# A change to a kernel

A Trainium2 kernel in raw Bass. Each change is traced through the code before it is run; then its result is given, and at the end why.

## The inputs

From the reference program:

~~~python
D_MODEL = 2048
BATCH = 1
SEQ = 256
DEPTH = 1
MIX_WIDTH = D_MODEL
DN_WIDTH = MIX_WIDTH // 2
DN_HEAD_DIM = 128
DN_HEADS = DN_WIDTH // DN_HEAD_DIM
POOL_WIDTH = MIX_WIDTH - DN_WIDTH
POOL_WINDOWS = (2, 4, 8, 16)
POOL_GROUPS = len(POOL_WINDOWS)
POOL_GROUP_DIM = POOL_WIDTH // POOL_GROUPS
SHORT_CONV = 4
CHUNK = 64
D_FF = 5632
FFN_CONV = 3
EPS = 1e-6
IN_WIDTH = 4 * DN_WIDTH + 2 * DN_HEADS + POOL_WIDTH
kernel_name = "hybrid_gdn_pool_convffn"
_drawn_inputs = setup_inputs
def setup_inputs(seed: int = 0) -> dict:
    key = jax.random.key(seed)
    ks = jax.random.split(key, 17)
    nrm = lambda k, shape, s: jax.random.normal(k, shape, dtype=jnp.float32) * s
    L = DEPTH
    dt = jnp.exp(jax.random.uniform(ks[5], (L, DN_HEADS), minval=math.log(1e-3), maxval=math.log(0.1)))
    return {
        "x": nrm(ks[0], (BATCH, SEQ, D_MODEL), 1.0),
        "norm1_w": 1.0 + nrm(ks[1], (L, D_MODEL), 0.02),
        "w_in": nrm(ks[2], (L, D_MODEL, IN_WIDTH), D_MODEL ** -0.5),
        "conv_qkv_w": nrm(ks[3], (L, SHORT_CONV, 3 * DN_WIDTH), SHORT_CONV ** -0.5),
        "a_log": jnp.log(jax.random.uniform(ks[4], (L, DN_HEADS), minval=1.0, maxval=16.0)),
        "dt_bias": dt + jnp.log(-jnp.expm1(-dt)),
        "out_norm_w": 1.0 + nrm(ks[6], (L, DN_HEAD_DIM), 0.02),
        "pool_w": nrm(ks[7], (L, POOL_GROUPS, POOL_GROUP_DIM, POOL_GROUP_DIM), POOL_GROUP_DIM ** -0.5),
        "pool_scale": 1.0 + nrm(ks[8], (L, POOL_WIDTH), 0.02),
        "w_out": nrm(ks[9], (L, MIX_WIDTH, D_MODEL), MIX_WIDTH ** -0.5),
        "norm2_w": 1.0 + nrm(ks[10], (L, D_MODEL), 0.02),
        "w_up": nrm(ks[11], (L, D_MODEL, 2 * D_FF), D_MODEL ** -0.5),
        "conv_ffn_w": nrm(ks[12], (L, FFN_CONV, 2 * D_FF), FFN_CONV ** -0.5),
        "conv_ffn_b": nrm(ks[13], (L, 2 * D_FF), 0.01),
        "w_down": nrm(ks[14], (L, D_FF, D_MODEL), D_FF ** -0.5),
        "final_norm_w": 1.0 + nrm(ks[15], (D_MODEL,), 0.02),
    }
def setup_inputs(seed=0):
    import zlib
    import numpy as np
    out = dict(_drawn_inputs(seed))
    spreads = {}
    factors = {'norm1_w': 3.317,
     'out_norm_w': 24.589,
     'pool_scale': 20.493,
     'norm2_w': 13.902,
     'conv_ffn_b': 27.463,
     'final_norm_w': 7.525}
    for name, (base, spread) in spreads.items():
        noise = np.random.default_rng([zlib.crc32(name.encode()), seed]).standard_normal(out[name].shape)
        drawn = base * np.exp(spread * noise) if base else spread * noise
        out[name] = __import__('jax').numpy.asarray(drawn.astype(out[name].dtype))
    for name, factor in factors.items():
        out[name] = (out[name] * factor).astype(out[name].dtype)
    return out
~~~

## The kernel

This version passes the check below. Parts that the changes do not touch are left out, as marked.

~~~python
from contextlib import ExitStack
import concourse.bass as bass
from concourse import mybir
F32 = mybir.dt.float32
F32R = mybir.dt.float32r
ALU = mybir.AluOpType
ACT = mybir.ActivationFunctionType
P = 128
EPS = 1e-6
PAD = 3
LEVELS = (2, 4, 8, 16, 32)
WINDOWS = (2, 4, 8, 16)
C_NM = 0
C_CAUSAL = C_NM + 6 * P
C_EYE2 = C_CAUSAL + 64
C_TRI = C_EYE2 + 64
C_HALF = C_TRI + P
C_BLOCK = C_HALF + 64
C_COUNT = C_HALF + 2 * P
C_IDENT = C_COUNT + 64
C_ONES = C_IDENT + P
C_ALL = C_ONES + P
# ... lines 23 to 42 left out
def hybrid_layer(nc, x, norm1_w, w_in, conv_qkv_w, a_log, dt_bias, out_norm_w, pool_w, pool_scale,
                 w_out, norm2_w, w_up, conv_ffn_w, conv_ffn_b, w_down, final_norm_w, table, out):
    SEQ, D = x.shape[1], x.shape[2]
    HEADS = a_log.shape[1]
    DN = HEADS * P
    FF = w_down.shape[1]
    KD = D // P
    KF = FF // P
    TT = SEQ // P
    PAIRS, CHUNKS = HEADS // 2, SEQ // 64
    J = PAIRS * CHUNKS
    QSCALE = float(P) ** -0.5
    assert (SEQ, D, HEADS, FF) == (256, 2048, 8, 5632)
    OUT_B, UP_B, DOWN_B = 10, 14, 36
    DOWN_U, DOWN_T = 4 * DOWN_B, 4 * DOWN_B
    DOWN_STEPS = KF // 4
    PASSES = KD // 4
    IN_COLS = [512 * i for i in range(6)] + [4 * DN + 2 * HEADS + 512 * i for i in range(2)] \
# ... lines 61 to 65 left out
    with ctx:
        def sb(name, shape, dt=F32, where=ctx):
            return where.enter_context(nc.sbuf_tensor(name, shape, dt))
        def sem(name):
            return ctx.enter_context(nc.semaphore(name))
        ps = ctx.enter_context(nc.psum_tensor("ps", [P, 8, 512], F32))
# ... lines 72 to 107 left out
        vb, kg, ktail = LT, Tm, X_
# ... lines 109 to 113 left out
        S = dt_s[:, :].rearrange("p (h n) -> p h n", n=P)
# ... lines 115 to 120 left out
        W = qkv[:, 1].rearrange("p h n -> p (h n)").rearrange("p (j h c) -> p j h c", j=J, h=2)
# ... lines 122 to 126 left out
        def gcol(i, n=16):
            return gates[:, 16 * i:16 * i + n]
        g_in, g_beta, g_g = gates[:, 0:32], gcol(2), gcol(3)
        g_t1, g_t2, g_sum, g_eg, g_kt, g_nbeg = gcol(4), gcol(5), gcol(6, 64), gcol(10), gcol(11), gcol(12)
# ... lines 131 to 137 left out
        def col(n):
            return cols[:, n:n + 1]
        def over(ap, n):
            return ap.unsqueeze(2).to_broadcast([ap.shape[0], ap.shape[1], n])
        def times(ap, n):
            return ap.unsqueeze(1).to_broadcast([ap.shape[0], n, ap.shape[1]])
        def js(p):
            return slice(CHUNKS * p, CHUNKS * p + CHUNKS)
        def hs(p):
            return slice(2 * p, 2 * p + 2)
        def pbank(p, n):
            return ps[:, 4 + p, :].rearrange("p (c n) -> p c n", n=n)
        HALF = (slice(0, 64), slice(64, 128))
# ... lines 151 to 169 left out
        x_turned, x_copied_act, x_copied_dve = sem("x_turned"), sem("x_copied_act"), sem("x_copied_dve")
# ... lines 171 to 175 left out
        gate_chain, minus_abs, gate_exp, gate_log, log_decay = sem("gate_chain"), sem("minus_abs"), sem("gate_exp"), sem("gate_log"), sem("log_decay")
        decay_sums, decay_summed, decay_exps, gates_ready = sem("decay_sums"), sem("decay_summed"), sem("decay_exps"), sem("gates_ready")
        diag_ready = sem("diag_ready")
        qk_sq, qk_sum, qk_root, qk_inv, norm_cols = (sem(n) for n in ("qk_sq", "qk_sum", "qk_root", "qk_inv", "norm_cols"))
        decay_rows, decay_diff, decay_bound, decay_exp, decay_ready, beta_decay, q_row, q_decay = (
            sem(n) for n in ("decay_rows", "decay_diff", "decay_bound", "decay_exp", "decay_ready", "beta_decay", "q_row", "q_decay"))
        kq, lt_ready, qkt_ready, qg_rows, qg_ready = (sem(n) for n in ("kq", "lt_ready", "qkt_ready", "qg_rows", "qg_ready"))
        tt_part, tt_first, t_turned, t_first = sem("tt_part"), sem("tt_first"), sem("t_turned"), sem("t_first")
        l_masked, lx, lx_copied, tlt, t_joined, t_back, tt_copied = (
            sem(n) for n in ("l_masked", "lx", "lx_copied", "tlt", "t_joined", "t_back", "tt_copied"))
        k_tok, k_scaled, v_tok, v_scaled, w_prod, w_copied = (
            sem(n) for n in ("k_tok", "k_scaled", "v_tok", "v_scaled", "w_prod", "w_copied"))
        v_prod, v_copied, so_prod, s_ready, o_copied = (sem(n) for n in ("v_prod", "v_copied", "so_prod", "s_ready", "o_copied"))
        o_sq, o_sum, o_root, o_inv, o_diag, o_row, o_normed, o_gated, o_hi, o_lo = (
            sem(n) for n in ("o_sq", "o_sum", "o_root", "o_inv", "o_diag", "o_row", "o_normed", "o_gated", "o_hi", "o_lo"))
        pool_chain, pooled, pool_prod, pool_out, pool_hi, pool_lo = (
            sem(n) for n in ("pool_chain", "pooled", "pool_prod", "pool_out", "pool_hi", "pool_lo"))
        scaled = sem("scaled")
        y_weighted, y_turned, stored = sem("y_weighted"), sem("y_turned"), sem("stored")
        y_kept = [sem("y_kept_act"), sem("y_kept_dve")]
        y_scaled = [sem("y_scaled_act"), sem("y_scaled_dve")]
        def halves(t, slot, h, k=4):
            n = 1024 // k
            return t[:, slot, :].rearrange("p (k n) -> p k n", k=k)[:, :, n * h:n * h + n]
        SCHEDULE = {4: ("decay_rows", 0), 7: ("q_row", 0), 9: ("kq", 0), 12: ("qg_rows", 0), 13: ("first", 0)}
        for l in range(len(LEVELS)):
            SCHEDULE[15 + 3 * l], SCHEDULE[16 + 3 * l] = ("lx", l), ("join", l)
            if l < len(LEVELS) - 1:
                SCHEDULE[17 + 3 * l] = ("turn", l)
        SCHEDULE.update({29: ("k_tok", 0), 33: ("v_tok", 0), 36: ("w", 0)})
        for c in range(CHUNKS):
            SCHEDULE[38 + 3 * c], SCHEDULE[39 + 3 * c] = ("values", c), ("outputs", c)
        SCHEDULE.update({49: ("mixer", 0), 51: ("o_sums", 0), 53: ("mix_split", 0), 55: ("o_rows", 0), 57: ("mix_split", 1)})
        QUARTERS = 64
        def pass_bank(d):
            return 4 if d % 2 == 0 else 0
        def y_piece(g, t):
            return xT[:, 4 * g + 2 * t:4 * g + 2 * t + 2, :].rearrange("p a n -> p (a n)")
        PIECES = [(0, 1, 1), (0, 0, 0), (1, 0, 1), (1, 1, 1), (2, 0, 0), (2, 1, 1), (3, 0, 0), (3, 1, 1)]
        block = ctx.enter_context(nc.Block())
        @block.sync
        def _(sp):
# ... lines 218 to 222 left out
            def load(u, slot, src, k, first=False):
                if not first:
                    sp.wait_ge(lo_split, 2 * (u - 1))
                sp.dma_start(raw[:, slot, :].rearrange("p (k n) -> p k n", k=k),
                             src.rearrange("(k p) n -> p k n", p=P)).then_inc(raw_loaded[slot], 16)
            def load_block(b, w, c0, order=(0, 1, 2, 3)):
                for i, r in enumerate(order):
                    load(4 * b + i, i % 2, w[512 * r:512 * r + 512, bass.ds(c0, 512)], 4)
# ... lines 231 to 265 left out
        def _(pool):
# ... lines 267 to 274 left out
            pool.wait_ge(decay_summed, 1)
            pool.tensor_tensor(diag_g, times(cst[:, C_EYE2:C_EYE2 + 64], J), over(g_cum, 64), ALU.mult).then_inc(diag_ready, 1)
            pool.wait_ge(norm_cols, 1)
            pool.wait_ge(qk_sum, 1)
            pool.tensor_tensor(diag_b, times(cst[:, C_EYE2:C_EYE2 + 64], J), over(g_brk, 64), ALU.mult).then_inc(diag_ready, 1)
            pool.tensor_tensor(qkt[:, :, :], times(cst[:, C_CAUSAL:C_CAUSAL + 64], J), over(g_rk, 64), ALU.mult).then_inc(diag_ready, 1)
            pool.wait_ge(norm_cols, 2)
            pool.tensor_tensor(diag_q, times(cst[:, C_EYE2:C_EYE2 + 64], J), over(g_qs, 64), ALU.mult).then_inc(diag_ready, 1)
            pool.wait_ge(norm_cols, 3)
            pool.tensor_tensor(diag_eq, times(cst[:, C_EYE2:C_EYE2 + 64], J), over(g_eq, 64), ALU.mult).then_inc(diag_ready, 1)
            pool.wait_ge(qg_rows, PAIRS)
            for l in range(len(LEVELS)):
# ... lines 287 to 320 left out
        def _(act_e):
            a = act_e
            def copy(o, i):
                return a.activation(o, i, ACT.Copy)
# ... lines 325 to 328 left out
            def hi_half(u, use, slot, h, k=4):
                if h == 0:
                    a.wait_ge(raw_loaded[slot], 16 * (use + 1))
                if not (isinstance(u, int) and u < 2):
                    a.wait_ge(slabs, 4 * (u - 2) + 2 * (h + 1))
                copy(halves(w_hi, slot, h, k), halves(raw, slot, h, k)).then_inc(hi_split, 1)
            def hi(b, i, k=4):
                for h in range(2):
                    hi_half(4 * b + i, 2 * b + i // 2, i % 2, h, k)
            def post_copy(t, slab, free=None, bank=0, n=None):
                for f in range(4):
                    a.wait_ge(slabs, slab + f + 1)
                    if free is not None:
                        a.wait_ge(free[0], free[1] + f)
                    copy(yb[:, f, :], ps[:, bank + f, 256:512]).then_inc(copied, 1)
                    if n is not None:
                        a.wait_ge(residual, n + f + 1)
                        a.activation(yb[:, f, :], xT[:, n - KD + f, :], ACT.Square).then_inc(squared, 1)
            def post_tap(ready, t, weight, bias):
                for f in range(4):
                    a.wait_ge(ready, t + f + 1)
                    a.activation(yb[:, f, :], ub[:, f, PAD:], ACT.Identity, scale=cols[:, bass.ds(weight + f, 1)],
                                 bias=0.0 if bias is None else cols[:, bass.ds(bias + f, 1)]).then_inc(tapped, 1)
            def post_square(t, n):
                for f in range(4):
                    a.wait_ge(residual, n + f + 1)
                    a.activation(yb[:, f, :], xT[:, bass.ds(t + f, 1), :].rearrange("p a n -> p (a n)"), ACT.Square).then_inc(squared, 1)
            def split_hi(group, g, n):
                a.wait_ge(normed, n + 4 * g + 4)
                copy(act[:, 4 * g:4 * g + 4, 0:SEQ], group).then_inc(act_hi, 1)
            for t in range(TT):
                a.wait_ge(x_loaded[t], 16)
                if t:
                    a.wait_ge(x_squared, t)
                a.activation(sqx, xtok[:, t, :], ACT.Square, accum_out=sq_acc[:, t:t + 1]).then_inc(x_squared, 1)
            a.wait_ge(x_squared, 2)
            a.wait_ge(filled, 1)
            a.activation(sq_acc[:, :], sq_acc[:, :], ACT.Sqrt, scale=1.0 / D, bias=eps[:, 0:1]).then_inc(x_root, 1)
            def copy_x(i):
                a.wait_ge(x_turned, i + 3)
                copy(xT[:, 2 * i:2 * i + 2, :], ps[:, i, :].rearrange("p (t n) -> p t n", n=SEQ)).then_inc(x_copied_act, 1)
            hi(0, 0)
            split_hi(h32[:, 0:4, :], 0, 0)
            copy_x(3)
            copy_x(4)
            copy_x(5)
            hi(0, 1)
            split_hi(h32[:, 4:8, :], 1, 0)
            hi(0, 2)
            split_hi(h32[:, 8:12, :], 2, 0)
            hi(0, 3)
            split_hi(h32[:, 12:16, :], 3, 0)
            def logits_act():
                a.wait_ge(logits, 1)
                copy(lg, ps[0:16, 4, 0:SEQ]).then_inc(logits_copied, 1)
                a.wait_ge(logits_copied, 1)
                for d in range(2):
                    last = copy(lgd[:, :, d, :], lg.rearrange("p (c n) -> p c n", n=64))
                last.then_inc(logits_twice, 1)
            def gates_act():
                a.wait_ge(par_loaded, 16 * 8)
                a.activation(al8, al8, ACT.Exp).then_inc(gate_exp, 1)
                a.wait_ge(minus_abs, 1)
                a.activation(g_t1, g_in[:, 0:16], ACT.Exp, scale=-1.0).then_inc(gate_exp, 1)
                a.activation(g_t2, g_t2, ACT.Exp).then_inc(gate_exp, 1)
                a.wait_ge(gate_exp, 3)
                a.activation(g_t2, g_t2, ACT.Ln, bias=1.0).then_inc(gate_log, 1)
            def qkv_silu(pair, f):
                a.activation(by_problem[:, bass.ds(pair, 1), :, f % 2, :].rearrange("p a c n -> p (a c) n"),
                             yb[:, f, :].rearrange("p (c n) -> p c n", n=64), ACT.Silu).then_inc(silu_done, 1)
            def norms_act():
                a.wait_ge(silu_done, 16)
                for d, k in ((sq_q, 0), (sq_k, 1)):
                    a.activation(d, qkv[:, k].rearrange("p h n -> p (h n)"), ACT.Square).then_inc(qk_sq, 1)
                a.wait_ge(decay_summed, 1)
                a.activation(g_eg, g_cum, ACT.Exp).then_inc(decay_exps, 1)
                a.activation(g_kt, g_kt, ACT.Exp).then_inc(decay_exps, 1)
                a.activation(g_sum[:, 32:64], g_sum[:, 32:64], ACT.Exp).then_inc(decay_exps, 1)
            def act_qkv_block(i, gates=False, norms=False):
                hi(i, 0)
                if gates:
                    logits_act()
                post_copy(4 * i - 4, 16 * i - 4)
                hi(i, 1)
                post_tap(evacuated, 4 * i - 4, QW + 72 + 4 * i - 4, None)
                if gates:
                    gates_act()
                if norms:
                    norms_act()
                hi(i, 2)
                for f in range(4):
                    a.wait_ge(convolved, 4 * i - 4 + f + 1)
                    qkv_silu(2 * i - 2 + f // 2, f)
                hi(i, 3)
# ... lines 423 to 426 left out
            def late_half(c):
                hi_half(24 + c // 2, 12 + c // 4, (c // 2) % 2, c % 2)
# ... lines 429 to 433 left out
            def act_step(step, k):
                for p in range(PAIRS):
                    n = PAIRS * k + p
                    if step == "decay_rows":
                        a.wait_ge(decay_bound, p + 1)
                        a.activation(decay[:, js(p), :], decay[:, js(p), :], ACT.Exp).then_inc(decay_exp, 1)
                    elif step == "first":
                        a.wait_ge(t_turned, p + 1)
                        copy(Tm[:, js(p), :], pbank(p, P)).then_inc(t_first, 1)
                    elif step == "lx":
                        a.wait_ge(lx, n + 1)
                        copy(X_[:, js(p), :], pbank(p, P)).then_inc(lx_copied, 1)
                    elif step == "turn":
                        a.wait_ge(t_back, n + 1)
                        copy(TT_[:, js(p), :], pbank(p, P)).then_inc(tt_copied, 1)
                    elif step == "w":
                        a.wait_ge(w_prod, p + 1)
                        copy(W[:, js(p)].rearrange("p j h c -> p (j h c)"), ps[:, 4 + p, :]).then_inc(w_copied, 1)
                    elif step == "values":
                        a.wait_ge(v_prod, n + 1)
                        for h in range(2):
                            last = copy(vnew[HALF[h], p, h, :], ps[HALF[h], 4 + p, 0:P])
                        last.then_inc(v_copied, 1)
                    elif step == "outputs":
                        a.wait_ge(so_prod, n + 1)
                        if k < CHUNKS - 1:
# ... lines 460 to 462 left out
                    elif step == "mixer":
                        for f in range(2):
                            a.wait_ge(pool_prod, p + 1)
                            a.activation(uT[:, 2 * p + f, :], ps[:, 4 + p, SEQ * f:SEQ * f + SEQ], ACT.Identity,
                                         scale=cols[:, PSC + 2 * p + f:PSC + 2 * p + f + 1]).then_inc(pool_out, 1)
                if step == "outputs" and k == CHUNKS - 1:
                    for p in range(PAIRS):
                        a.wait_ge(o_copied, PAIRS * k + p + 1)
                        a.activation(sq_o[:, hs(p), :], oT[:, hs(p), :], ACT.Square).then_inc(o_sq, 1)
                elif step == "o_sums":
                    a.wait_ge(o_sum, 1)
                    a.activation(g_ro, ps[:, 4, 0:16], ACT.Sqrt, scale=1.0 / P, bias=eps[:, 0:1]).then_inc(o_root, 1)
                    z_silu(0)
                elif step == "mix_split":
# ... lines 477 to 479 left out
            def z_silu(n):
                for f in range(4):
                    a.wait_ge(evacuated, 32 + n + f + 1)
                    a.activation(zT[:, n + f, :], ub[:, f, PAD:], ACT.Silu).then_inc(silu_done, 1)
# ... lines 484 to 494 left out
            def heads_hi(p):
                a.wait_ge(o_gated, p + 1)
                a.wait_ge(slabs, 4 * 38 + 4 * (p // 2 + 1))
                copy(act[:, 8 + 2 * p:10 + 2 * p, 0:SEQ], oT[:, hs(p), :]).then_inc(o_hi, 1)
# ... lines 499 to 507 left out
            def act_out_block(b, i, first=False):
                hi(b, 0)
                post_copy(4 * b - 4, 16 * b - 4, None if first else (summed, 4 * i - 7))
                hi(b, 1)
                hi(b, 2)
                post_square(4 * i - 4, 4 * i - 4)
                hi(b, 3)
            def weighted_hi(g):
                a.wait_ge(residual, 4 * g + 4)
                a.wait_ge(slabs, 4 * (UP_B * 4 - 4) + 4 * g + 4)
                for t in range(4 * g, 4 * g + 4):
                    last = a.activation(act[:, t, 0:SEQ], xT[:, t, :], ACT.Identity, scale=cols[:, N2 + t:N2 + t + 1])
                last.then_inc(act_hi, 1)
# ... lines 521 to 538 left out
            a.wait_ge(sums_ready, 1)
            a.activation(rstd[:, :], ps[:, 4, 0:SEQ], ACT.Sqrt, scale=1.0 / D, bias=eps[:, 0:1]).then_inc(root_ready, 1)
            def act_up_block(b, i, prev, first=False):
                hi(b, 0)
# ... lines 543 to 559 left out
            def product_split_hi(i):
                for f in range(4):
                    a.wait_ge(product, 4 * i + f + 1)
                    copy(fact[:, bass.ds(4 * i + f, 1), 0:SEQ], yb[:, f:f + 1, :]).then_inc(product_hi, 1)
# ... lines 564 to 567 left out
            def hi_down(d, n, i=0):
                u = DOWN_U + DOWN_STEPS * d + n
                for h in range(2):
                    hi_half(u + 2 * i, u // 2 + i, u % 2, h)
# ... lines 572 to 596 left out
            a.wait_ge(sums_ready, 2)
            a.activation(y_rstd[:, :], ps[:, 6, 0:TT], ACT.Sqrt, scale=1.0 / D, bias=eps[:, 0:1]).then_inc(root_ready, 1)
            a.wait_ge(rstd_ready, 2)
            for g, t, e in PIECES:
                if e == 0:
                    a.wait_ge(y_kept[t] if g < 3 else y_turned, g + 1 if g < 3 else 8)
                    a.activation(y_piece(g, t), y_piece(g, t) if g < 3 else ps[:, pass_bank(3) + t, :], ACT.Copy,
                                 scale=y_rstd[:, t:t + 1]).then_inc(y_scaled[0], 1)
        @block.vector
        def _(v):
            def lo_half(u2, slot, h, k=4):
                v.wait_ge(hi_split, u2 + 1)
                v.tensor_tensor(halves(w_lo, slot, h, k), halves(raw, slot, h, k),
                                halves(w_hi, slot, h, k).bitcast(F32), ALU.subtract).then_inc(lo_split, 1)
            def lo(b, i, k=4):
                for h in range(2):
                    lo_half(8 * b + 2 * i + h, i % 2, h, k)
            def post_add(t, used=None, bank=0, tiles=range(4)):
                for f in tiles:
                    v.wait_ge(copied, t + f + 1)
                    if used is not None:
                        v.wait_ge(used[0], used[1] + f)
                    v.tensor_tensor(ub[:, f, PAD:], ps[:, bank + f, 0:256], yb[:, f, :], ALU.add).then_inc(evacuated, 1)
            def tap(f, back, weight, done, n):
                v.scalar_tensor_tensor(out=yb[:, f, :], in0=ub[:, f, PAD - back:PAD - back + SEQ],
                                       scalar=cols[:, bass.ds(weight + f, 1)], in1=yb[:, f, :],
                                       op0=ALU.mult, op1=ALU.add).then_inc(done, 1)
            def conv_qkv(t):
                for f in range(4):
                    v.wait_ge(tapped, t + f + 1)
                    tap(f, 1, QW + 48 + t, tap1, t)
                for f in range(4):
                    v.wait_ge(tap1, t + f + 1)
                    tap(f, 2, QW + 24 + t, tap2, t)
                for f in range(4):
                    v.wait_ge(tap2, t + f + 1)
                    tap(f, 3, QW + t, convolved, t)
            def conv_ffn(n, t):
                for f in range(4):
                    v.wait_ge(tapped, 24 + n + f + 1)
                    tap(f, 1, CW + 88 + t, tap1, t)
                for f in range(4):
                    v.wait_ge(tap1, 24 + n + f + 1)
                    tap(f, 2, CW + t, convolved, t)
            def post_residual(t, n, evac, tiles=range(4)):
                for f in tiles:
                    v.wait_ge(evacuated, evac + f + 1)
                    x_t = xT[:, bass.ds(t + f, 1), :]
                    v.tensor_tensor(x_t, x_t, ub[:, f:f + 1, PAD:], ALU.add).then_inc(residual, 1)
            def post_sum(n, first=False, tiles=range(4)):
                for f in tiles:
                    v.wait_ge(squared, n + f + 1)
                    if first and f == 0:
                        v.tensor_copy(sumsq[:, :], yb[:, f, :]).then_inc(summed, 1)
                    else:
                        v.wait_ge(summed, n + f)
                        v.tensor_tensor(sumsq[:, :], sumsq[:, :], yb[:, f, :], ALU.add).then_inc(summed, 1)
            def split_lo(group, g, n):
                v.wait_ge(act_hi, n + g + 1)
                v.tensor_tensor(act[:, 4 * g:4 * g + 4, SEQ:], group, act[:, 4 * g:4 * g + 4, 0:SEQ].bitcast(F32),
                                ALU.subtract).then_inc(act_lo, 1)
            for i in (6, 7, 0, 1, 2):
                v.wait_ge(x_turned, (i - 6) % 8 + 1)
                v.tensor_copy(xT[:, 2 * i:2 * i + 2, :], ps[:, i, :].rearrange("p (t n) -> p t n", n=SEQ)).then_inc(x_copied_dve, 1)
            v.wait_ge(x_root, 1)
            v.reciprocal(sq_acc[:, :], sq_acc[:, :]).then_inc(x_rstd, 1)
            v.wait_ge(x_rstd, 1)
            v.wait_ge(ident_loaded, 16)
            for t in range(TT):
                v.tensor_scalar(rdiag[:, t, :], ident[:, :], sq_acc[:, t:t + 1], None, ALU.mult).then_inc(x_diag, 1)
            v.wait_ge(par_turned, 1)
            v.tensor_copy(cols[:, 0:57], ps[:, 6, 0:57]).then_inc(cols_ready, 1)
            v.wait_ge(cols_ready, 1)
            v.wait_ge(rstd_rows, 1)
            v.wait_ge(x_squared, 2)
            v.wait_ge(x_copied_dve, 5)
            for g in range(4):
                if g:
                    v.wait_ge(x_copied_act, 1 if g == 1 else 3)
                for t in range(4 * g, 4 * g + 4):
                    v.scalar_tensor_tensor(out=h32[:, t, :], in0=xT[:, t, :], scalar=cols[:, N1 + t:N1 + t + 1],
                                           in1=ps[:, 7, 0:SEQ], op0=ALU.mult, op1=ALU.mult).then_inc(normed, 1)
                lo_half(2 * g, g % 2, 0)
                split_lo(h32[:, 4 * g:4 * g + 4, :], g, 0)
                lo_half(2 * g + 1, g % 2, 1)
            v.wait_ge(par_turned, 2)
            v.tensor_copy(cols[:, 57:505], ps[:, 6, 57:505]).then_inc(cols_ready, 1)
            v.wait_ge(cols_ready, 2)
            chained = [0]
            def link(ins):
                chained[0] += 1
                ins.then_inc(gate_chain, 1)
                v.wait_ge(gate_chain, chained[0])
            def gates_in():
                heads = g_in.rearrange("p (k j c) -> p k j c", k=2, c=CHUNKS)
                v.wait_ge(logits_turned, 1)
                for h in range(2):
                    last = v.tensor_copy(heads[HALF[h]], ps[HALF[h], 5, 0:64].rearrange(
                        "p (c k j h) -> p h k j c", c=CHUNKS, k=2, h=2)[:, h])
                link(last)
                v.wait_ge(par_loaded, 16 * 8)
                for h in range(2):
                    bias = dt8[HALF[h]].rearrange("p (j h) -> p h j", h=2)[:, h]
                    last = v.tensor_tensor(heads[HALF[h], 1], heads[HALF[h], 1], over(bias, CHUNKS), ALU.add)
                link(last)
                y = g_in[:, 16:32]
                v.scalar_tensor_tensor(out=g_t2, in0=y, scalar=-1.0, in1=y, op0=ALU.mult, op1=ALU.min).then_inc(minus_abs, 1)
            def gates_out():
                y = g_in[:, 16:32]
                v.wait_ge(gate_log, 1)
                link(v.tensor_scalar(g_t1, g_t1, 1.0, None, ALU.add))
                link(v.reciprocal(g_beta, g_t1))
                link(v.scalar_tensor_tensor(out=g_t3, in0=y, scalar=0.0, in1=g_t2, op0=ALU.max, op1=ALU.add))
                for h in range(2):
                    ea = al8[HALF[h]].rearrange("p (j h) -> p h j", h=2)[:, h]
                    sp_h = g_t3[HALF[h]].rearrange("p (j c) -> p j c", c=CHUNKS)
                    last = v.scalar_tensor_tensor(out=g_g[HALF[h]].rearrange("p (j c) -> p j c", c=CHUNKS), in0=sp_h, scalar=-1.0,
                                                  in1=over(ea, CHUNKS), op0=ALU.mult, op1=ALU.mult)
                last.then_inc(log_decay, 1)
            def dve_qkv_block(i, gates=False, first=False, sums=False):
                lo(i, 0)
                post_add(4 * i - 4, None if first else (convolved, 4 * i - 7))
                if sums:
                    v.wait_ge(decay_sums, 1)
                    link(v.tensor_copy(g_sum, ps[:, 5, 64:128]))
                    v.tensor_tensor(g_kt, g_tot, g_cum, ALU.subtract).then_inc(decay_summed, 1)
                lo(i, 1)
                if gates:
                    gates_in()
                conv_qkv(4 * i - 4)
                if gates:
                    gates_out()
                lo(i, 2)
                lo(i, 3)
            v.wait_ge(filled, 1)
            dve_qkv_block(1, gates=True, first=True)
            with v.Fori(2, 5) as i:
                dve_qkv_block(i)
            dve_qkv_block(5, sums=True)
            def late_half(c):
                lo_half(48 + c, (c // 2) % 2, c % 2)
            late_half(0)
# ... lines 739 to 748 left out
            v.scalar_tensor_tensor(out=g_nbeg, in0=g_brk, scalar=-1.0, in1=g_eg, op0=ALU.mult, op1=ALU.mult)
            v.tensor_tensor(g_kt, g_kt, g_rk, ALU.mult).then_inc(gates_ready, 1)
            def dve_step(step, k):
                if step == "decay_rows":
                    for p in range(PAIRS):
                        v.wait_ge(decay_rows, p + 1)
                        v.tensor_tensor(decay[:, js(p), :], ps[:, 4 + p, 0:SEQ].rearrange("p (j n) -> p j n", n=64),
                                        over(g_cum[:, js(p)], 64), ALU.subtract).then_inc(decay_diff, 1)
                    for p in range(PAIRS):
                        v.wait_ge(decay_diff, p + 1)
                        v.tensor_scalar(decay[:, js(p), :], decay[:, js(p), :], 0.0, None, ALU.min).then_inc(decay_bound, 1)
                    v.wait_ge(diag_ready, 3)
                    for p in range(PAIRS):
                        v.wait_ge(decay_exp, p + 1)
                        v.tensor_tensor(decay[:, js(p), :], decay[:, js(p), :], qkt[:, js(p), :], ALU.mult).then_inc(decay_ready, 1)
                    for p in range(PAIRS):
                        v.wait_ge(decay_ready, p + 1)
                        v.tensor_tensor(bdec[:, js(p), :], ps[:, 4 + p, SEQ:].rearrange("p (j n) -> p j n", n=64),
                                        decay[:, js(p), :], ALU.mult).then_inc(beta_decay, 1)
                if step == "q_row":
                    for p in range(PAIRS):
                        v.wait_ge(q_row, p + 1)
                        v.tensor_tensor(qkt[:, js(p), :], ps[:, 4 + p, 0:SEQ].rearrange("p (j n) -> p j n", n=64),
                                        decay[:, js(p), :], ALU.mult).then_inc(q_decay, 1)
                if step == "kq":
                    v.wait_ge(zeroed, 1)
                    for p in range(PAIRS):
# ... lines 776 to 781 left out
                        v.wait_ge(q_decay, p + 1)
                        v.tensor_tensor(qkt[:, js(p), :], pbank(p, P)[:, :, 0:64], qkt[:, js(p), :], ALU.mult).then_inc(qkt_ready, 1)
                    for p in range(PAIRS):
                        v.wait_ge(lt_ready, p + 1)
                        v.tensor_tensor(TT_[:, js(p), :], LT[:, js(p), :], times(cst[:, C_NM + 5 * P:C_NM + 6 * P], CHUNKS),
                                        ALU.mult).then_inc(tt_part, 1)
                    for p in range(PAIRS):
                        v.wait_ge(tt_part, p + 1)
                        v.tensor_tensor(TT_[:, js(p), :], TT_[:, js(p), :], times(ident[:, :], CHUNKS), ALU.add).then_inc(tt_first, 1)
                if step == "qg_rows":
                    for p in range(PAIRS):
# ... lines 793 to 798 left out
                if step == "join":
                    for p in range(PAIRS):
                        v.wait_ge(tlt, PAIRS * k + p + 1)
                        t_ = (Tm, TT_)[k == len(LEVELS) - 1][:, js(p), :]
                        v.tensor_tensor(t_, t_, pbank(p, P), ALU.add).then_inc(t_joined, 1)
                if step == "k_tok":
                    v.wait_ge(gates_ready, 1)
                    for p in range(PAIRS):
                        v.wait_ge(k_tok, p + 1)
                        v.tensor_tensor(kg[:, js(p), :], pbank(p, P), over(g_nbeg[:, js(p)], P), ALU.mult)
                        v.tensor_tensor(ktail[:, js(p), :], pbank(p, P), over(g_kt[:, js(p)], P), ALU.mult).then_inc(k_scaled, 1)
                if step == "v_tok":
                    for p in range(PAIRS):
                        v.wait_ge(v_tok, p + 1)
                        v.tensor_tensor(vb[:, js(p), :], pbank(p, P), over(g_beta[:, js(p)], P), ALU.mult).then_inc(v_scaled, 1)
                if step == "outputs" and k < CHUNKS - 1:
                    for p in range(PAIRS):
                        v.wait_ge(so_prod, PAIRS * k + p + 1)
                        for h in range(2):
                            new = ps[:, 4 + p, 256 + P * h:256 + P * h + P]
# ... lines 819 to 837 left out
                if step == "o_rows":
                    for p in range(PAIRS):
                        v.wait_ge(o_row, p + 1)
                        v.tensor_tensor(oT[:, hs(p), :], oT[:, hs(p), :], pbank(p, SEQ), ALU.mult).then_inc(o_normed, 1)
                    gate_heads(0)
            def gate_heads(g):
                v.wait_ge(silu_done, 28 + 4 * g)
                for p in (2 * g, 2 * g + 1):
                    v.wait_ge(o_normed, p + 1)
                    v.scalar_tensor_tensor(out=oT[:, hs(p), :], in0=oT[:, hs(p), :], scalar=cols[:, ONW:ONW + 1], in1=zT[:, hs(p), :],
                                           op0=ALU.mult, op1=ALU.mult).then_inc(o_gated, 1)
# ... lines 849 to 861 left out
            def heads_lo(p):
                v.wait_ge(o_hi, p + 1)
                v.tensor_tensor(act[:, 8 + 2 * p:10 + 2 * p, SEQ:], oT[:, hs(p), :], act[:, 8 + 2 * p:10 + 2 * p, 0:SEQ].bitcast(F32),
                                ALU.subtract).then_inc(o_lo, 1)
# ... lines 866 to 874 left out
            def dve_out_block(b, i, first=False):
                lo(b, 0)
                post_add(4 * b - 4, (silu_done, 29) if first else (residual, 4 * i - 7))
                lo(b, 1)
                post_residual(4 * i - 4, 4 * i - 4, 4 * b - 4)
                lo(b, 2)
                lo(b, 3)
                post_sum(4 * i - 4, first)
            def weighted_lo(g):
                v.wait_ge(act_hi, 4 + g + 1)
                for t in range(4 * g, 4 * g + 4):
                    last = v.scalar_tensor_tensor(out=act[:, t, SEQ:], in0=xT[:, t, :], scalar=cols[:, N2 + t:N2 + t + 1],
                                                  in1=act[:, t, 0:SEQ].bitcast(F32), op0=ALU.mult, op1=ALU.subtract)
                last.then_inc(act_lo, 1)
# ... lines 889 to 923 left out
            def products(i):
                for f in range(4):
                    v.wait_ge(convolved, 24 + 8 * i + 4 + f + 1)
                    v.wait_ge(silu_done, 32 + 4 * i + f + 1)
                    v.tensor_tensor(yb[:, f, :], yb[:, f, :], gb[:, f, :], ALU.mult).then_inc(product, 1)
            def product_split_lo(i):
                for f in range(4):
                    v.wait_ge(product_hi, 4 * i + f + 1)
                    k = bass.ds(4 * i + f, 1)
                    v.tensor_tensor(fact[:, k, SEQ:], yb[:, f:f + 1, :], fact[:, k, 0:SEQ].bitcast(F32),
                                    ALU.subtract).then_inc(product_lo, 1)
# ... lines 935 to 938 left out
            def lo_down(d, n, i=0):
                u = DOWN_U + DOWN_STEPS * d + n
                for h in range(2):
                    lo_half(2 * u + h + 4 * i, u % 2, h)
            def post_weight(g):
                for t in range(4 * g, 4 * g + 4):
                    v.wait_ge(squared, 16 + t + 1)
                    v.tensor_scalar(xT[:, t, :], xT[:, t, :], cols[:, NF + t:NF + t + 1], None, ALU.mult).then_inc(y_weighted, 1)
# ... lines 947 to 987 left out
        def _(t_e):
            t = t_e
            def slab(slot, f, k, x, start, stop, bank):
                n_cols = 2048 // k
                wh = w_hi[:, slot, :].rearrange("p (k n) -> p k n", k=k)
                wl = w_lo[:, slot, :].rearrange("p (k n) -> p k n", k=k)
                for n in range(k):
                    c = slice(P * f, P * f + P)
                    t.matmul(ps[:, bank, :], wh[:, n, c], x[n], start=start and n == 0, stop=False)
                    last = t.matmul(ps[:, bank, 0:SEQ], wl[:, n, c], x[n][:, 0:SEQ], start=False, stop=stop and n == k - 1)
                return last
            def quarter(b, i, f):
                if f % 2 == 0:
                    t.wait_ge(lo_split, 8 * b + 2 * i + f // 2 + 1)
                if i == 0 and not (isinstance(b, int) and b == 0):
                    t.wait_ge(evacuated, 4 * b + f - 3)
                slab(i % 2, f, 4, [act[:, 4 * i + n, :] for n in range(4)], i == 0, i == 3, f).then_inc(slabs, 1)
            def unit(b, i):
                for f in range(4):
                    quarter(b, i, f)
# ... lines 1008 to 1015 left out
                        last.then_inc(x_turned, 1)
            t.wait_ge(norms_loaded, 16 * 5)
            t.wait_ge(x_copied_dve, 2)
            t.transpose(ps[:, 6, 0:57], staged[0:57, 0, :], ident[0:57, 0:57]).then_inc(par_turned, 1)
            t.wait_ge(ones_loaded, 16)
            for n in range(TT):
                t.wait_ge(x_diag, n + 1)
                last = t.matmul(ps[:, 7, P * n:P * n + P], ones[:, :], rdiag[:, n, :], start=True, stop=True)
            last.then_inc(rstd_rows, 1)
            t.wait_ge(x_copied_dve, 5)
            t.wait_ge(x_copied_act, 1)
            for i in range(4):
                t.wait_ge(act_lo, i + 1)
                unit(0, i)
                if i == 2:
                    t.wait_ge(par_loaded, 16 * 8)
                    at = CB
                    for tile, rows in ((1, 88), (2, 88), (3, 88), (4, 88), (5, 96)):
                        last = t.transpose(ps[:, 6, at:at + rows], staged[0:rows, tile, :], ident[0:rows, 0:rows])
                        at += rows
                    last.then_inc(par_turned, 1)
            t.wait_ge(normed, KD)
            t.wait_ge(x_copied_act, 3)
            for k in range(KD):
                last = t.matmul(ps[0:16, 4, 0:SEQ], w_log[:, k, :], h32[:, k, :], start=k == 0, stop=k == KD - 1)
            last.then_inc(logits, 1)
            unit(1, 0)
            t.wait_ge(logits_twice, 1)
            for c in range(CHUNKS):
                last = t.matmul(ps[:, 5, 16 * c:16 * c + 16], lgd[:, c].rearrange("p d n -> p (d n)"), ident[0:16, 0:16],
                                start=True, stop=True)
            last.then_inc(logits_turned, 1)
# ... lines 1048 to 1066 left out
            def broadcast(out, lhsT, diag, p):
                return t.matmul(out, lhsT, diag[:, js(p), :].rearrange("p j n -> p (j n)"), start=True, stop=True)
            def pe_step(step, k):
                for p in range(PAIRS):
                    bank = 4 + p
                    n = PAIRS * k + p
                    if step == "decay_rows":
                        t.wait_ge(diag_ready, 2)
                        t.wait_ge(gates_ready, 1)
                        broadcast(ps[:, bank, 0:SEQ], cst[:, C_BLOCK:C_BLOCK + P], diag_g, p)
                        broadcast(ps[:, bank, SEQ:], cst[:, C_BLOCK:C_BLOCK + P], diag_b, p).then_inc(decay_rows, 1)
# ... lines 1078 to 1102 left out
                    elif step in ("lx", "join", "turn"):
# ... lines 1104 to 1110 left out
                        for c in range(CHUNKS):
                            j = CHUNKS * p + c
                            o = ps[:, bank, P * c:P * c + P]
                            if step == "lx":
                                last = t.matmul(o, masked[:, j, :], Tm[:, j, :], start=True, stop=True)
                            elif step == "turn":
                                last = t.transpose(o, Tm[:, j, :], ident[:, :])
                            elif k < len(LEVELS) - 1:
                                last = t.matmul(o, TT_[:, j, :], X_[:, j, :], start=True, stop=True)
                            else:
                                last = t.matmul(o, X_[:, j, :], TT_[:, j, :], start=True, stop=True)
                        last.then_inc({"lx": lx, "join": tlt, "turn": t_back}[step], 1)
                    elif step in ("k_tok", "v_tok"):
                        if step == "k_tok":
                            t.wait_ge(t_joined, PAIRS * (len(LEVELS) - 1) + p + 1)
                        else:
                            t.wait_ge(k_scaled, p + 1)
                            t.wait_ge(silu_done, 24)
                        for c in range(CHUNKS):
                            tokens = by_problem[:, (PAIRS if step == "k_tok" else 2 * PAIRS) + p, c]
                            last = t.transpose(ps[:, bank, P * c:P * c + P], tokens.rearrange("p h n -> p (h n)"), ident[:, :])
                        last.then_inc(k_tok if step == "k_tok" else v_tok, 1)
                    elif step == "w":
                        t.wait_ge(v_scaled, p + 1)
                        for c in range(CHUNKS):
                            last = t.matmul(ps[:, bank, P * c:P * c + P], kg[:, CHUNKS * p + c, :], TT_[:, CHUNKS * p + c, :],
                                            start=True, stop=True)
                        last.then_inc(w_prod, 1)
# ... lines 1139 to 1202 left out
            def down_unit(d, n, i=0):
                u = DOWN_U + DOWN_STEPS * d + n
                for f in range(4):
                    if f % 2 == 0:
                        t.wait_ge(lo_split, 2 * u + f // 2 + 1 + 4 * i)
                    if n == 0 and d:
                        t.wait_ge(evacuated, DOWN_T + 4 * (d - 2) + f + 1)
                    x = [fact[:, bass.ds(8 * i + 4 * n + k, 1), :].rearrange("p a n -> p (a n)") for k in range(4)]
                    slab(u % 2, f, 4, x, n == 0, n == DOWN_STEPS - 1, pass_bank(d) + f).then_inc(slabs, 1)
            def turn(g):
                t.wait_ge(y_weighted, 4 * g + 4)
                for n in range(TT):
                    for k in range(4):
                        last = t.transpose(ps[:, pass_bank(g) + n, P * k:P * k + P], xT[:, 4 * g + k, P * n:P * n + P], ident[:, :])
                    last.then_inc(y_turned, 1)
# ... lines 1218 to 1239 left out
_INS = ["x", "norm1_w", "w_in", "conv_qkv_w", "a_log", "dt_bias", "out_norm_w", "pool_w", "pool_scale",
        "w_out", "norm2_w", "w_up", "conv_ffn_w", "conv_ffn_b", "w_down", "final_norm_w"]
def kernel(**inputs):
# ... lines 1243 to 1250 left out
    for name, a in arrays.items():
        args.append(nc.dram_tensor(name, a.shape, mybir.dt.from_np(a.dtype), kind="ExternalInput").ap())
    shape = arrays["in_x"].shape
    args.append(nc.dram_tensor("out_y", shape, F32, kind="ExternalOutput").ap())
# ... lines 1255 to 1258 left out
~~~

## The check

Each version is built for the chip and then run in the instruction-level simulator with its race detector on. The run must end, and the outputs must be finite and agree with the reference within bounds. A version can fail by a data race, a semaphore race, a deadlock, NaN or inf, wrong values, a read of memory that it has not written, or a refusal by the build. The simulator fills memory that was never written with NaN and refuses most reads of bytes that still belong to an earlier tile. The race detector takes semaphore waits and drains, with what follows from them, as order. Queue order serves between TensorE's matmuls and transposes, except in the row-tile case below; on another engine it does not order a compute instruction's write after an earlier compute instruction's read, whatever the distance. It also counts as data races, when nothing orders them, two engines on one PSUM bank and 32-partition quadrant, reads included; two matmuls from different row tiles of one tiling mode into one bank and quadrant; and two Pool instructions in which different Q7 cores both read or both write the same 16 partitions, the cores being counted from each operand's start partition. A wait on an engine's compute instruction covers its earlier compute instructions. Most reads of SBUF or PSUM bytes last written under another tensor's name are refused, padding included.

## Change 1, to the kernel above

~~~diff
--- before.py
+++ after.py
@@ -183,6 +183,7 @@
         tt_part, tt_first, t_turned, t_first = sem("tt_part"), sem("tt_first"), sem("t_turned"), sem("t_first")
         l_masked, lx, lx_copied, tlt, t_joined, t_back, tt_copied = (
             sem(n) for n in ("l_masked", "lx", "lx_copied", "tlt", "t_joined", "t_back", "tt_copied"))
+        k_decayed = sem("k_decayed")
         k_tok, k_scaled, v_tok, v_scaled, w_prod, w_copied = (
             sem(n) for n in ("k_tok", "k_scaled", "v_tok", "v_scaled", "w_prod", "w_copied"))
         v_prod, v_copied, so_prod, s_ready, o_copied = (sem(n) for n in ("v_prod", "v_copied", "so_prod", "s_ready", "o_copied"))
@@ -202,10 +203,10 @@
             SCHEDULE[15 + 3 * l], SCHEDULE[16 + 3 * l] = ("lx", l), ("join", l)
             if l < len(LEVELS) - 1:
                 SCHEDULE[17 + 3 * l] = ("turn", l)
-        SCHEDULE.update({29: ("k_tok", 0), 33: ("v_tok", 0), 36: ("w", 0)})
+        SCHEDULE.update({29: ("k_tok", 0), 31: ("v_tok", 0), 34: ("w", 0)})
         for c in range(CHUNKS):
-            SCHEDULE[38 + 3 * c], SCHEDULE[39 + 3 * c] = ("values", c), ("outputs", c)
-        SCHEDULE.update({49: ("mixer", 0), 51: ("o_sums", 0), 53: ("mix_split", 0), 55: ("o_rows", 0), 57: ("mix_split", 1)})
+            SCHEDULE[36 + 4 * c], SCHEDULE[38 + 4 * c] = ("values", c), ("outputs", c)
+        SCHEDULE.update({51: ("mixer", 0), 53: ("o_sums", 0), 54: ("mix_split", 0), 57: ("o_rows", 0), 58: ("mix_split", 1)})
         QUARTERS = 64
         def pass_bank(d):
             return 4 if d % 2 == 0 else 0
@@ -367,6 +368,8 @@
             def copy_x(i):
                 a.wait_ge(x_turned, i + 3)
                 copy(xT[:, 2 * i:2 * i + 2, :], ps[:, i, :].rearrange("p (t n) -> p t n", n=SEQ)).then_inc(x_copied_act, 1)
+            copy_x(0)
+            copy_x(1)
             hi(0, 0)
             split_hi(h32[:, 0:4, :], 0, 0)
             copy_x(3)
@@ -406,9 +409,9 @@
                 a.activation(g_sum[:, 32:64], g_sum[:, 32:64], ACT.Exp).then_inc(decay_exps, 1)
             def act_qkv_block(i, gates=False, norms=False):
                 hi(i, 0)
+                post_copy(4 * i - 4, 16 * i - 4)
                 if gates:
                     logits_act()
-                post_copy(4 * i - 4, 16 * i - 4)
                 hi(i, 1)
                 post_tap(evacuated, 4 * i - 4, QW + 72 + 4 * i - 4, None)
                 if gates:
@@ -446,6 +449,11 @@
                     elif step == "turn":
                         a.wait_ge(t_back, n + 1)
                         copy(TT_[:, js(p), :], pbank(p, P)).then_inc(tt_copied, 1)
+                    elif step == "k_tok":
+                        a.wait_ge(k_scaled, p + 1)
+                        for j in range(CHUNKS * p, CHUNKS * p + CHUNKS):
+                            last = a.activation(ktail[:, j, :], pbank(p, P)[:, j % CHUNKS, :], ACT.Copy, scale=g_kt[:, j:j + 1])
+                        last.then_inc(k_decayed, 1)
                     elif step == "w":
                         a.wait_ge(w_prod, p + 1)
                         copy(W[:, js(p)].rearrange("p j h c -> p (j h c)"), ps[:, 4 + p, :]).then_inc(w_copied, 1)
@@ -655,24 +663,28 @@
                 v.wait_ge(act_hi, n + g + 1)
                 v.tensor_tensor(act[:, 4 * g:4 * g + 4, SEQ:], group, act[:, 4 * g:4 * g + 4, 0:SEQ].bitcast(F32),
                                 ALU.subtract).then_inc(act_lo, 1)
-            for i in (6, 7, 0, 1, 2):
+            def copy_x(i):
                 v.wait_ge(x_turned, (i - 6) % 8 + 1)
                 v.tensor_copy(xT[:, 2 * i:2 * i + 2, :], ps[:, i, :].rearrange("p (t n) -> p t n", n=SEQ)).then_inc(x_copied_dve, 1)
+            copy_x(6)
+            copy_x(7)
             v.wait_ge(x_root, 1)
             v.reciprocal(sq_acc[:, :], sq_acc[:, :]).then_inc(x_rstd, 1)
             v.wait_ge(x_rstd, 1)
             v.wait_ge(ident_loaded, 16)
             for t in range(TT):
                 v.tensor_scalar(rdiag[:, t, :], ident[:, :], sq_acc[:, t:t + 1], None, ALU.mult).then_inc(x_diag, 1)
+            copy_x(2)
             v.wait_ge(par_turned, 1)
             v.tensor_copy(cols[:, 0:57], ps[:, 6, 0:57]).then_inc(cols_ready, 1)
             v.wait_ge(cols_ready, 1)
             v.wait_ge(rstd_rows, 1)
             v.wait_ge(x_squared, 2)
-            v.wait_ge(x_copied_dve, 5)
+            v.wait_ge(x_copied_dve, 3)
+            v.wait_ge(x_copied_act, 2)
             for g in range(4):
                 if g:
-                    v.wait_ge(x_copied_act, 1 if g == 1 else 3)
+                    v.wait_ge(x_copied_act, 3 if g == 1 else 5)
                 for t in range(4 * g, 4 * g + 4):
                     v.scalar_tensor_tensor(out=h32[:, t, :], in0=xT[:, t, :], scalar=cols[:, N1 + t:N1 + t + 1],
                                            in1=ps[:, 7, 0:SEQ], op0=ALU.mult, op1=ALU.mult).then_inc(normed, 1)
@@ -724,9 +736,9 @@
                 if gates:
                     gates_in()
                 conv_qkv(4 * i - 4)
+                lo(i, 2)
                 if gates:
                     gates_out()
-                lo(i, 2)
                 lo(i, 3)
             v.wait_ge(filled, 1)
             dve_qkv_block(1, gates=True, first=True)
@@ -805,8 +817,7 @@
                     v.wait_ge(gates_ready, 1)
                     for p in range(PAIRS):
                         v.wait_ge(k_tok, p + 1)
-                        v.tensor_tensor(kg[:, js(p), :], pbank(p, P), over(g_nbeg[:, js(p)], P), ALU.mult)
-                        v.tensor_tensor(ktail[:, js(p), :], pbank(p, P), over(g_kt[:, js(p)], P), ALU.mult).then_inc(k_scaled, 1)
+                        v.tensor_tensor(kg[:, js(p), :], pbank(p, P), over(g_nbeg[:, js(p)], P), ALU.mult).then_inc(k_scaled, 1)
                 if step == "v_tok":
                     for p in range(PAIRS):
                         v.wait_ge(v_tok, p + 1)
@@ -1022,8 +1033,8 @@
                 t.wait_ge(x_diag, n + 1)
                 last = t.matmul(ps[:, 7, P * n:P * n + P], ones[:, :], rdiag[:, n, :], start=True, stop=True)
             last.then_inc(rstd_rows, 1)
-            t.wait_ge(x_copied_dve, 5)
-            t.wait_ge(x_copied_act, 1)
+            t.wait_ge(x_copied_dve, 3)
+            t.wait_ge(x_copied_act, 3)
             for i in range(4):
                 t.wait_ge(act_lo, i + 1)
                 unit(0, i)
@@ -1035,7 +1046,7 @@
                         at += rows
                     last.then_inc(par_turned, 1)
             t.wait_ge(normed, KD)
-            t.wait_ge(x_copied_act, 3)
+            t.wait_ge(x_copied_act, 5)
             for k in range(KD):
                 last = t.matmul(ps[0:16, 4, 0:SEQ], w_log[:, k, :], h32[:, k, :], start=k == 0, stop=k == KD - 1)
             last.then_inc(logits, 1)
@@ -1124,7 +1135,7 @@
                         if step == "k_tok":
                             t.wait_ge(t_joined, PAIRS * (len(LEVELS) - 1) + p + 1)
                         else:
-                            t.wait_ge(k_scaled, p + 1)
+                            t.wait_ge(k_decayed, p + 1)
                             t.wait_ge(silu_done, 24)
                         for c in range(CHUNKS):
                             tokens = by_problem[:, (PAIRS if step == "k_tok" else 2 * PAIRS) + p, c]
~~~

### Trace

1. The diff, hunk by hunk.
 - A semaphore `k_decayed` is added.
 - `SCHEDULE` moves: v_tok 33 to 31, w 36 to 34, values to 36+4c, outputs to 38+4c, mixer 51, o_sums 53, mix_split 54 and 58, o_rows 57.
 - ScalarE takes `copy_x(0)` and `copy_x(1)` before `hi(0, 0)` (banks 0 and 1, xT tiles 0 to 3).
 - `post_copy` goes ahead of `logits_act` in `act_qkv_block`.
 - ScalarE gets a k_tok step that writes `ktail` from banks 4 to 7.
 - VectorE copies banks 6 and 7, then 2 after the `rdiag` work; its waits become dve 3, act 2, act 3/5.
 - VectorE `gates_out` moves behind `lo(i, 2)`.
 - VectorE k_tok keeps only the kg product.
 - TensorE waits become dve 3 / act 3, then act 5, and v_tok waits on `k_decayed`.

2. Do the schedule keys collide? The level steps take 15 to 28 without a gap (l=4: 27, 28). Then come 29, 31, 34, then 36, 38, 40, 42, 44, 46, 48, 50, then 51, 53, 54, 57, 58. All are distinct and below 64. The order of named steps is the old one, so each producer step still precedes its consumer step. The loops that walk the table are left out, as is part of mix_split. The printed split guard, `a.wait_ge(slabs, 4 * 38 + 4 * (p // 2 + 1))`, counts slabs and not schedule positions.

3. Can o_sums or o_rows block the quarters? `z_silu(0)` waits evacuated 33 to 36, which are block 8's tiles. The late quarters start at block 6, so block 8 is quarters 32 to 47. The step at 53 comes later than the old 51, so its slabs were issued earlier on TensorE. `gate_heads(0)` at 57 waits silu_done 28, met by `z_silu(0)` at 53. The step v_tok, now at 31, waits silu_done 24. The v tiles are 20 to 23 of block 5, whose slabs all precede quarter 0. The exact place of their silu is left out; the printed lines show no cycle.

4. The x copies: what does each x_turned value name? VectorE uses `(i - 6) % 8 + 1`: bank 6 is 1, 7 is 2, 0 is 3, 1 is 4, 2 is 5, 3 is 6, 5 is 8. ScalarE's `i + 3` gives bank 0: 3, bank 1: 4, bank 3: 6. Both formulas agree. Each bank is copied once: VectorE 6, 7, 2 (x_copied_dve 1, 2, 3) and ScalarE 0, 1, 3, 4, 5 (x_copied_act 1 to 5).

5. Who reuses those banks?
 - The bank 6 transpose waits `x_copied_dve, 2`, which is banks 6 and 7. The rstd matmul into bank 7 stands behind that same wait.
 - `unit(0, 0)` writes banks 0 to 3. TensorE waits dve 3 (bank 2) and act 3 (0, 1, 3), so all four are freed.
 - Logits write bank 4 after act 5, which covers banks 4 and 5. `logits_turned` into bank 5 follows on the same engine.

 No count is short.

6. Does VectorE read xT before it is written? Group 0 reads tiles 0 to 3, from banks 0 and 1: `v.wait_ge(x_copied_act, 2)`. Group 1 reads tiles 4 to 7: bank 2 under dve 3, bank 3 under act 3. Group 2 reads banks 4 and 5 under act 5. Group 3 reads banks 6 and 7, inside dve 3. Every tile has its wait.

7. Could the early ScalarE copies deadlock? They need x_turned 3 and 4, which TensorE produces in the x transposes ahead of its waits for norms and x_diag. VectorE reaches `copy_x(2)` after x_diag, needing only x_root, and the Sqrt precedes the copies on ScalarE. ScalarE's next wait, normed 4 in `split_hi`, needs VectorE past act 2, already given, and past `rstd_rows`, which needs x_diag 2. ScalarE then copies 3 after `split_hi` of group 0. VectorE's group 1 waits act 3, but before it come `lo_half(0)` and `split_lo` of group 0, whose act_hi is given before `copy_x(3)`. `lo_half(1, ...)` needs hi_split 2 from `hi(0, 0)`. It moves on.

8. `post_copy` before `logits_act`, i=1. ScalarE waits slabs 13 to 16, given by unit(0, 3), which TensorE issues before the logits matmuls. Copied 1 to 4 lets VectorE `post_add` give evacuated 1 to 4. TensorE's `unit(1, 0)` needs exactly these, with lo_split from `hi(1, 0)` and `lo(1, 0)`. Then `logits_act` waits logits 1, issued before unit(1, 0), and `logits_twice` releases TensorE. Banks: `post_copy` reads 0 to 3, logits sits in 4. Where `lg` and `lgd` live is left out; they are not placed in yb or ub by any printed line.

9. `gates_out` after `lo(1, 2)`. `lo(1, 2)` waits hi_split from `hi(1, 2)`, which on ScalarE stands behind `gates_act`. That needs `minus_abs`, given in `gates_in` earlier. `hi(1, 2)` also waits slabs 18 and 20 (4*(6-2)+2 and +4), given by unit(1, 0). Before it, `post_tap` needs evacuated 4 only. So `lo(1, 2)` ends without anything from `gates_out`. The `link` counts keep their program order, so gate_chain values still match.

10. The k_tok split. For p=0 TensorE gives k_tok 1. VectorE reads bank 4 into kg and raises k_scaled to 1. ScalarE waits `k_scaled, p + 1`, then reads bank 4 while VectorE goes to bank 5. The pairing repeats at p=3 with bank 7. The PSUM page of the Trainium skill (PSUM — Partial Sum Buffer) makes two readers on one bank and quadrant a collision; here the wait separates them.

11. Is TensorE held off bank 4+p until both reads end? v_tok waits `k_decayed, p + 1`. That increment is on the fourth ScalarE activation, and the check says a wait covers earlier ones on that engine. It also implies k_scaled p+1. Closed for p=0 to 3.

12. Is `ktail` (X_) free, and `g_kt` ready? The last X_ reads are the level 4 joins; TensorE waits t_joined 16+p+1 before k_tok p, so k_scaled is downstream. `g_kt` is final at gates_ready, which VectorE waits before any kg, so k_scaled carries it. Columns: j = 4p + c selects g_kt[:, j], and `j % CHUNKS` selects c, the same values as `over(g_kt[:, js(p)], P)`. A [128, 1] scale with `ACT.Copy` is used already for y_piece. Later TensorE readers of ktail follow its own k_decayed wait in v_tok; readers of kg in w wait v_scaled, after k_scaled.

13. Weighing. Nothing printed fails. The riskiest new access is ScalarE's read of banks 4 to 7 beside VectorE and before the v transposes. It is closed by `a.wait_ge(k_scaled, p + 1)` and `t.wait_ge(k_decayed, p + 1)`. The remaining risk lies in the omitted schedule loops and buffer aliases. The forecast is a pass.

Verdict before the run: it passes the check (chance of passing: 85 in 100).

### Result

The version passed the check.

## Why change 1 passed

A near version failed with a data race:

~~~text
PsumBankConflict: PSUM bank conflict (core 0): Activation READ(ps) and the earlier DVE READ(ps) both use PSUM bank 4, partitions 0-31, and nothing orders them: the earlier instruction is DVE instruction #279 and engine Activation is only synchronized with DVE instructions through #275.
Prior Instruction I-2901 : DVE TensorTensor wait:S[k_tok]>=1 out=[dt.float32@scr_set+2048:[[8192, 128], [1, 512]]] in=[dt.float32@ps_set+2048:[[4096, 128], [1, 512]], dt.float32@gates_set+192:[[240, 128], [1, 4], [0, 128]]] op=AluOpType.mult  update:S[k_scaled]++1
[cut]
~~~

From that version to this one:

~~~diff
--- before.py
+++ after.py
@@ -451,6 +451,5 @@
                         copy(TT_[:, js(p), :], pbank(p, P)).then_inc(tt_copied, 1)
                     elif step == "k_tok":
-                        a.wait_ge(gates_ready, 1)
-                        a.wait_ge(k_tok, p + 1)
+                        a.wait_ge(k_scaled, p + 1)
                         for j in range(CHUNKS * p, CHUNKS * p + CHUNKS):
                             last = a.activation(ktail[:, j, :], pbank(p, P)[:, j % CHUNKS, :], ACT.Copy, scale=g_kt[:, j:j + 1])
@@ -1137,5 +1136,4 @@
                             t.wait_ge(t_joined, PAIRS * (len(LEVELS) - 1) + p + 1)
                         else:
-                            t.wait_ge(k_scaled, p + 1)
                             t.wait_ge(k_decayed, p + 1)
                             t.wait_ge(silu_done, 24)
~~~

The change could most easily have broken in the split k_tok step. VectorE still scales bank `4 + p` into `kg`, and ScalarE now reads the same bank into `ktail`. ScalarE's `a.wait_ge(k_scaled, p + 1)` puts its read after VectorE's read of that bank, since the increment sits on the kg product itself.

The near version had `a.wait_ge(gates_ready, 1)` and `a.wait_ge(k_tok, p + 1)` there. Both engines were then released by the same transposes. The message names that pair: the DVE TensorTensor waiting `S[k_tok]>=1`, output at `scr_set`, and an Activation read of bank 4, partitions 0-31, with Activation synchronized only through DVE #275 against #279.

The deciding rule is in the check, and the Trainium skill's PSUM page states it too: two engines on one bank and quadrant collide, reads included.

The near version's TensorE wait on `k_scaled` could go because `k_decayed` at p + 1 now follows `k_scaled` at p + 1. So `t.wait_ge(k_decayed, p + 1)` holds the v transposes behind both reads. `gates_ready` likewise reaches ScalarE through VectorE's own `v.wait_ge(gates_ready, 1)` before the kg product.

On a chip. No chip run of this version is shown, and a pass in the simulator leaves that open.

The trace in hindsight. The forecast was right. Steps 10 and 11 decided it: `k_scaled` separates the two readers of banks 4 to 7, and `k_decayed` carries both to TensorE. Recounted: x_turned values 1, 2, 5 for VectorE's banks 6, 7, 2 and 3, 4, 6 for ScalarE's 0, 1, 3; act 2, 3, 5 and dve 3; `hi(1, 2)` waits slabs 18 and 20; level steps fill 15 to 28. One detail is false: step 3 gives the v tiles as 20 to 23 of block 5, but v is the last third of the 24 qkv tiles, so they are tiles 16 to 23, of blocks 4 and 5; the slabs of both blocks precede quarter 0, so the conclusion stands. Step 7 also passes over printed load waits: VectorE waits `ident_loaded` before the `rdiag` work, and ScalarE's `hi(0, 0)` waits `raw_loaded` before `split_hi`. The other steps hold. Steps 2, 3, 8 and 12 rested partly on left-out lines: the table walk, the silu of block 5, the place of `lg` and `lgd`, and the alias of X_. The pass settles those doubts for the simulator only.

To carry over. When one of two reads of a PSUM bank and quadrant moves to another engine, check that something holds the second reader behind the first reader's read, such as a wait on that read's own increment (a wait on the producer's alone does not), and that the bank's next writer is held behind the last reader.
